# A change to a kernel

A Trainium2 kernel in raw Bass. Each change is traced through the code before it is run; then its result is given, and at the end why.

## The inputs

From the reference program:

~~~python
D_MODEL = 1024
BATCH = 1
SEQ = 256
DEPTH = 1
DEC_BATCH = 8
DEC_SEQ = 1
PAST_LEN = 2048
PAGE_SIZE = 128
HG_HEADS = 8
HG_KEY = 128
HG_VAL = D_MODEL // HG_HEADS
HG_KW = HG_HEADS * HG_KEY
HG_VW = HG_HEADS * HG_VAL
HG_CHUNK = 32
POOL_WINDOWS = (2, 4, 8, 16)
POOL_GROUPS = 4
POOL_W = D_MODEL
POOL_GW = POOL_W // POOL_GROUPS
POOL_BUF = 15
N_EXPERTS = 32
TOP_K = 4
D_FF = D_MODEL
SWIGLU_LIMIT = 7.0
SWIGLU_ALPHA = 1.702
MOE_BLOCK = 128
PLE_DIM = 256
EPS = 1e-6
IN_COLS = 2 * HG_KW + 2 * HG_VW + POOL_W + 2 * D_MODEL
kernel_name = "hgrn2_pool_gated_moe_ple_step"
_drawn_inputs = setup_inputs
def setup_inputs(seed: int = 0) -> dict:
    key = jax.random.key(seed)
    ks = iter(jax.random.split(key, 32))
    def nrm(shape, scale):
        return scale * jax.random.normal(next(ks), shape, jnp.float32)
    def gain(shape):
        return 1.0 + nrm(shape, 0.05)
    return {
        "x_prompt": nrm((BATCH, SEQ, D_MODEL), 1.0),
        "x_sample": nrm((DEC_BATCH, DEC_SEQ, D_MODEL), 1.0),
        "p_prompt": nrm((DEPTH, BATCH, SEQ, PLE_DIM), 1.0),
        "p_sample": nrm((DEPTH, DEC_BATCH, DEC_SEQ, PLE_DIM), 1.0),
        "state_hgrn": nrm((DEPTH, DEC_BATCH, HG_HEADS, HG_KEY, HG_VAL), 0.5),
        "state_pool": nrm((DEPTH, DEC_BATCH, POOL_BUF, POOL_W), 1.0),
        "g_mix": gain((DEPTH, D_MODEL)),
        "w_in": nrm((DEPTH, D_MODEL, IN_COLS), D_MODEL ** -0.5),
        "hg_lb_logits": nrm((DEPTH + 1, HG_KW), 0.1),
        "hg_norm": gain((DEPTH, HG_VAL)),
        "w_pool": nrm((DEPTH, POOL_GROUPS, POOL_GW, POOL_GW), POOL_GW ** -0.5),
        "pool_scale": gain((DEPTH, POOL_W)),
        "w_out": nrm((DEPTH, D_MODEL, D_MODEL), D_MODEL ** -0.5),
        "g_ffn": gain((DEPTH, D_MODEL)),
        "w_router": nrm((DEPTH, D_MODEL, N_EXPERTS), D_MODEL ** -0.5),
        "b_router": nrm((DEPTH, N_EXPERTS), 0.01),
        "w_gate": nrm((DEPTH, N_EXPERTS, D_MODEL, D_FF), D_MODEL ** -0.5),
        "b_gate": nrm((DEPTH, N_EXPERTS, D_FF), 0.01),
        "w_up": nrm((DEPTH, N_EXPERTS, D_MODEL, D_FF), D_MODEL ** -0.5),
        "b_up": nrm((DEPTH, N_EXPERTS, D_FF), 0.01),
        "w_down": nrm((DEPTH, N_EXPERTS, D_FF, D_MODEL), D_FF ** -0.5),
        "b_down": nrm((DEPTH, N_EXPERTS, D_MODEL), 0.01),
        "g_ple": gain((DEPTH, D_MODEL)),
        "w_ple_gate": nrm((DEPTH, D_MODEL, D_MODEL), D_MODEL ** -0.5),
        "w_ple_proj": nrm((DEPTH, PLE_DIM, D_MODEL), PLE_DIM ** -0.5),
        "g_final": gain((D_MODEL,)),
    }
def setup_inputs(seed=0):
    import zlib
    import numpy as np
    out = dict(_drawn_inputs(seed))
    spreads = {}
    factors = {'b_gate': 8.0, 'b_up': 8.0, 'b_down': 8.0, 'g_ple': 7.31}
    for name, (base, spread) in spreads.items():
        noise = np.random.default_rng([zlib.crc32(name.encode()), seed]).standard_normal(out[name].shape)
        drawn = base * np.exp(spread * noise) if base else spread * noise
        out[name] = __import__('jax').numpy.asarray(drawn.astype(out[name].dtype))
    for name, factor in factors.items():
        out[name] = (out[name] * factor).astype(out[name].dtype)
    return out
~~~

## The kernel

This version passes the check below. Parts that the changes do not touch are left out, as marked.

~~~python
from contextlib import ExitStack
import numpy as np
import concourse.bass as bass
from concourse import mybir
F32 = mybir.dt.float32
I32 = mybir.dt.int32
U32 = mybir.dt.uint32
ALU = mybir.AluOpType
ACT = mybir.ActivationFunctionType
AX_X = mybir.AxisListType.X
P = 128
D = 1024
SEQ = 256
NS = 8
T = SEQ + NS
TS = (P, P, NS)
NT = len(TS)
ORD = (2, 0, 1)
KD = D // P
H = 8
CH = 32
# ... lines 22 to 24 left out
NE = 32
TOPK = 4
CAP = 64
NBLK = -(-T // CAP)
# ... lines 29 to 33 left out
HALF = 512
PLE = 256
GRAN = 2048
NGRAN = 3 * D * D // (P * GRAN)
RING = 16
PAIRS = NE // 2
# ... lines 40 to 45 left out
def bank_jobs():
    jobs = []
# ... lines 48 to 78 left out
    jobs += [(("x1", 0, 0), 7, "v"), (("x1", 0, 1), 0, "v")]
    jobs += [(("xq", 2, 0), 1, "v"), (("xq", 0, 0), 2, "v"), (("xq", 0, 1), 5, "v")]
# ... lines 81 to 97 stand in the diff
          w_up, b_up, w_down, b_down, g_ple, w_ple_gate, w_ple_proj, g_final,
          y_prompt, y_sample, new_hgrn_prompt, new_pool_prompt, new_hgrn_sample, new_pool_sample):
    jobs = bank_jobs()
    order = {name: n for n, (name, _, _) in enumerate(jobs)}
    drainer = {name: e for name, _, e in jobs}
    drain_count, before = {}, {}
    seen, last = {"a": 0, "v": 0}, {}
    for name, bank, e in jobs:
        seen[e] += 1
        drain_count[name] = seen[e]
        before[name] = last.get(bank)
        last[bank] = name
    with ExitStack() as ctx:
        def sem(name):
            return ctx.enter_context(nc.semaphore(name))
        arena = ctx.enter_context(nc.sbuf_tensor("arena", [P, 53208], F32))
        bank = [ctx.enter_context(nc.psum_tensor(f"bank{n}", [P, HALF], F32)) for n in range(8)]
        at = [0]
        def take(floats):
            at[0] += floats
            assert at[0] <= 53208, at[0]
            return at[0] - floats
        def view(start, floats, rows=P):
            return arena[0:rows, start:start + floats]
        R = take(NGRAN * GRAN)
        X = take(3 * D)
        HT = take(KD * T)
        HG = take(5 * KD * T)
        V = take(3 * D)
# ... lines 127 to 130 left out
        ident = view(take(P), P)
# ... lines 132 to 135 left out
        BAND = take(4 * (144 + P))
# ... lines 137 to 149 left out
        br_b = view(take(NE), NE)
        gple = view(take(KD), KD)
        gmix = view(take(KD), KD)
        gffn = view(take(KD), KD)
        power = view(take(1), 1)
# ... lines 155 to 161 stand in the diff
        qk = view(take(8), 8, NS)
        def rows3(start):
            return view(start, 3 * D).rearrange("p (t d) -> p t d", t=3)
        def heads(start):
            return view(start, KD * T).rearrange("p (k t) -> p k t", k=KD)
# ... lines 167 to 201 left out
        wproj = view(V + D, 2048).rearrange("p (k n) -> p k n", k=2)
        bias_gu = view(V, HALF)
        bias_dd = view(V + HALF, HALF)
        xT_e = view(G12, D)
        y_sb = sig_sb = view(G12 + D, D)
        g_sb = actT = view(TMP, D)
        u_sb = act_sb = view(G0, D)
        comb = view(BAND, T)
# ... lines 210 to 221 left out
        lg, msk, wdn = (small(NE) for _ in range(3))
        hit = small(TOPK * NE).rearrange("p t (k e) -> p t k e", k=TOPK)
# ... lines 224 to 237 stand in the diff
        filled = sem("bank_filled")
# ... lines 239 to 243 left out
        s_x = [sem(f"x_tile{t}_loaded") for t in range(NT)]
        s_w = [sem(f"w_in_slot{n}_loaded") for n in range(NSLOT)]
        names = ("gmix pscale gffnr lbin hgn br wr wpool s0 wout bufrows bias bdown wproj gple gfin ptok").split()
        ld = {n: sem(f"{n}_loaded") for n in names}
# ... lines 248 to 275 left out
        s_half = [sem(f"first_half_of_last_piece{n}_loaded") for n in range(2)]
# ... lines 277 to 285 stand in the diff
        s_up = sem("up_sums_ready")
# ... lines 287 to 291 left out
        s_xe = sem("expert_input_ready")
        s_cT = sem("combine_matrix_in_psum")
        s_c = sem("combine_matrix_ready")
        s_aT = sem("activation_transposed")
# ... lines 296 to 303 stand in the diff
        s_h2l = sem("normalised_rows_of_last_tile_ready")
        s_early = {n: sem(f"early_piece{n}_loaded") for n in early}
# ... lines 306 to 312 stand in the diff
        s_sqf = sem("final_squares_summed")
# ... lines 314 to 320 left out
        def fill_done(ins, name):
            ins.then_inc(filled, 1)
        def wait_filled(eng, name):
            eng.wait_ge(filled, order[name] + 1)
        def wait_drained(eng, name):
            eng.wait_ge(drained[drainer[name]], drain_count[name])
        def drain_done(ins, name):
            ins.then_inc(drained[drainer[name]], 1)
        def job_bank(name):
            return bank[jobs[order[name]][1]]
        def lanes(t):
            return slice(0, TS[t])
        def toks(t):
            return slice(t * P, t * P + TS[t])
        def halves(h):
            return slice(h * HALF, (h + 1) * HALF)
        def pieces(t):
            return range(2 if t < 2 else 4)
        def cols(t, n):
            return halves(n) if t < 2 else slice(n * 256, (n + 1) * 256)
        def piece(name):
            _, t, n = name
            return job_bank(name)[:, :] if t < 2 else job_bank(name)[32 * n:32 * n + NS, 0:256]
# ... lines 344 to 351 left out
        def turned_bank(name, dst, copy):
# ... lines 353 to 355 left out
            src = job_bank(name)[:, 0:(ks_.stop - ks_.start) * n].rearrange("p (k t) -> p k t", t=n)
# ... lines 357 to 361 left out
        def _(sp):
# ... lines 363 to 427 left out
            for j in range(2):
                for one in range(2):
                    at_ = 2 * NGRAN * PER - 2 + one
                    sp.wait_ge(s_used, 2 * NGRAN * (PAIRS - PER) + at_ + 3)
                    done = s_gr[at_ % RING] if j else s_half[one]
# ... lines 433 to 443 left out
        def _(pool):
# ... lines 445 to 501 left out
            pool.dma_start(bufrows[0:NS * BUF], rows_of).then_inc(ld["bufrows"], 16)
# ... lines 503 to 507 left out
            pool.dma_start(ptok[:, 0:2, :], p_prompt[0, 0].rearrange("(t p) d -> p t d", p=P)).then_inc(ld["ptok"], 16)
            pool.dma_start(ptok[0:NS, 2, :], p_sample[0, :, 0, :]).then_inc(ld["ptok"], 16)
            wait_filled(pool, ("ypT", KD - 1))
            for r in range(4):
                rows = slice(r * NE, (r + 1) * NE)
                pool.dma_start(bias_gu[rows], (b_gate, b_up)[r // 2][0][:, halves(r % 2)]).then_inc(ld["bias"], 16)
                pool.dma_start(bias_dd[rows], b_down[0][:, halves(r % 2)]).then_inc(ld["bdown"], 16)
# ... lines 515 to 517 left out
            for r in range(4):
                rows = slice(r * NE, (r + 1) * NE)
                step(pool.tensor_copy(esel[rows].rearrange("p (e c) -> p e c", e=2),
                                      ident[rows, r * NE:r * NE + 2].unsqueeze(2).to_broadcast([NE, 2, CAP])))
            for r in range(4):
                rows = slice(r * NE, (r + 1) * NE)
                step(pool.tensor_copy(eis[rows, 0:NBLK * NE].rearrange("p (b e) -> p b e", e=NE),
# ... lines 525 to 532 stand in the diff
                for t, first, n, parts_ in ((0, 12, 1, 2), (2, 14, 3, 1), (1, 16, 4, 3)):
                    s = stat[lanes(t), first:first + 1]
                    pool.wait_ge(s_sqf, 6 * r1 + n)
                    step(pool.tensor_scalar(s, s, EPS, None, ALU.add))
                    for c in range(1, parts_):
                        more_ = stat[lanes(t), first + c:first + c + 1]
                        pool.wait_ge(s_sqf, 6 * r1 + n + c)
                        step(pool.tensor_tensor(more_, more_, s, ALU.add))
                        s = more_
                    pool.tensor_tensor(s, s, power[lanes(t)], ALU.pow).then_inc(s_fin, 1)
# ... lines 543 to 547 left out
        def _(pe):
            def begin(name):
                if before[name]:
                    wait_drained(pe, before[name])
# ... lines 552 to 799 left out
            def every_other(k):
                first = 2 * P * (k // 2) + k % 2
# ... lines 802 to 845 left out
            def rank(t, lhs, rows, s, start, stop):
                return pe.matmul(bank[4][rows, t * NE:(t + 1) * NE], lhs, msk[lanes(s), s, :], start=start, stop=stop,
                                 skip_group_check=True)
# ... lines 849 to 864 left out
            def turn_weights():
                pe.wait_ge(s_rt, 4)
                begin(("wT",))
                for t in range(NT):
                    for r in range(4):
# ... lines 870 to 890 stand in the diff
                    begin(("pT", k))
                    for t in range(NT):
                        ins = pe.transpose(job_bank(("pT", k))[:, toks(t)], ptok[lanes(t), t, k * P:(k + 1) * P],
                                           ident[lanes(t), lanes(t)])
                    fill_done(ins, ("pT", k))
            GATE, UP, AT, XG, Y, CT = bank[0:2], bank[2:4], bank[4:6], bank[6:8], bank[0:2], bank[7]
# ... lines 897 to 905 left out
            def gather_samples(halves_=range(2)):
                for k in range(4):
                    for c in halves_:
                        rows = slice(32 * c, 32 * c + NS)
# ... lines 910 to 913 left out
            def turn_half(out, src, c, signal=None):
                for j in range(4):
                    k = 4 * c + j
                    ins = pe.transpose(out[c][:, j * P:(j + 1) * P], src[:, every_other(k)], ident)
# ... lines 918 to 932 stand in the diff
                    for one in range(2):
# ... lines 934 to 944 left out
                def products(m, out, src, first, steps=range(4)):
                    for g in steps:
# ... lines 947 to 952 left out
                        if m == 0 and g == 2:
# ... lines 954 to 972 stand in the diff
                            for one in range(2):
# ... lines 974 to 993 left out
                def biases(rs, n_esel):
                    pe.wait_ge(s_esel, n_esel)
                    for r in rs:
                        rows = slice(r * NE, (r + 1) * NE)
                        pe.matmul((GATE + UP)[r][:, :], esel[rows], bias_gu[rows], start=True, stop=False,
                                  tile_position=(r * NE, 0))
                def next_gate_steps():
                    biases(range(2), i + 2)
                    for g in range(3):
                        if g != 1:
                            pe.wait_ge(s_xe, 2 * i + 3 + g // 2)
# ... lines 1005 to 1014 left out
                if opening:
                    for name in (("lg", 0), ("lg", 1), ("xq", 0, 0), ("x1", 1, 0)):
                        wait_drained(pe, name)
                    pe.wait_ge(ld["bias"], 64)
                    biases(range(4), i + 1)
# ... lines 1020 to 1047 stand in the diff
                for t in range(NT):
                    ins = pe.transpose(CT[:, toks(t)], ohw[lanes(t), t, :], ident[lanes(t), lanes(t)])
                ins.then_inc(s_cT, 1)
                products(2, Y, actT, True).then_inc(s_y, 1)
                pe.wait_ge(s_c, i + 1)
# ... lines 1053 to 1107 stand in the diff
                            if k == KD - 1:
                                fill_done(ins, ("pg" + r, t, n))
                def first_gate(ks):
# ... lines 1111 to 1120 stand in the diff
                                begin(name)
                            ins = pe.matmul(gate_piece(r, 0, half), xT[:, k, toks(0)],
                                            gran[k // 2][:, k % 2, gate_cols(0, half)],
# ... lines 1124 to 1141 stand in the diff
                gate(1, 1)
                gate(1, 2)
# ... lines 1144 to 1158 left out
            with pe.If(more > 0):
                pe.wait_ge(s_out, 64)
                pe.wait_ge(s_oh, PAIRS + 1)
                gather(range(KD))
                gather_samples()
                with pe.Fori(1, NBLK) as b:
                    with pe.Fori(0, PAIRS // PER) as q:
# ... lines 1166 to 1176 stand in the diff
            def copy_out(name, dst, src):
                wait_filled(act, name)
                drain_done(act.activation(dst, src, ACT.Copy), name)
            def turned(tag, dst, tiles=range(NT)):
# ... lines 1181 to 1186 left out
            def rms(s, n, done, lane=0):
                act.wait_ge(s_act, chain[0])
                act.activation(s, s, ACT.Sqrt, bias=eps[lane:lane + s.shape[0]], scale=1.0 / n).then_inc(done, 1)
            def sum_squares(src, dst, s):
                chain[0] += 1
                act.activation(dst, src, ACT.Square, accum_out=s).then_inc(s_act, 1)
            def squares(scratch, count, tiles=range(NT)):
                for t in tiles:
                    if count == 0:
                        act.wait_ge(s_x[t], 16)
                    else:
                        wait_drained(act, ("x1", t, pieces(t)[-1]))
# ... lines 1199 to 1218 left out
            for t in range(2):
                name = ("hT", t, 0)
                wait_filled(act, name)
                for k in range(4):
                    ins = act.activation(hT[:, k, toks(t)], job_bank(name)[:, k * P:(k + 1) * P], ACT.Copy,
                                         scale=gmix[:, k:k + 1])
# ... lines 1225 to 1308 left out
            def pool_gate(blocks):
                for c in blocks:
                    name = ("gbT", c)
                    wait_filled(act, name)
                    drain_done(act.activation(gbT[:, c, :], job_bank(name)[:, 0:T], ACT.Sigmoid), name)
# ... lines 1314 to 1320 left out
            act.activation(h2[32:32 + NS, 2, :], h2[0:NS, 2, :], ACT.Copy).then_inc(s_h2s, 1)
            squares(lambda t: h2[:, t, :], 1, (1,))
            act.wait_ge(s_rinv, 1)
            act.activation(h2[:, 1, :], x[:, 1, :], ACT.Copy, scale=stat[:, 5:6]).then_inc(s_h2l, 1)
# ... lines 1325 to 1327 left out
            def rows_in(i, c):
                act.wait_ge(s_xg, 2 * i + c + 1)
                for k in range(4 * c, 4 * c + 4):
# ... lines 1331 to 1339 stand in the diff
                act.wait_ge(s_gclip, i + 1)
                act.activation(sig_sb, g_sb, ACT.Sigmoid, scale=ALPHA).then_inc(s_gsig, 1)
                if second:
# ... lines 1343 to 1354 stand in the diff
                act.activation(comb, bank[7][:, 0:T], ACT.Copy).then_inc(s_c, 1)
                if last:
                    act.wait_ge(s_yh, 1)
                    act.activation(y_sb[:, halves(0)], bank[0][:, :], ACT.Copy).then_inc(s_yhs, 1)
                else:
                    act.wait_ge(s_y, i + 1)
                    act.activation(y_sb[:, halves(0)], bank[0][:, :], ACT.Copy).then_inc(s_ys, 1)
# ... lines 1362 to 1386 stand in the diff
                    w = gate_cols(t, n) if t < 2 else slice(0, D)
                    nth = 6 * (1 if r else 0) + (0, 3, 2)[t] + n
                    act.wait_ge(s_xfin, nth + 1)
                    if (t, n) == (0, 0):
                        act.wait_ge(s_sq3, first + 3)
                    else:
# ... lines 1393 to 1402 stand in the diff
                    gated(2, n)
# ... lines 1404 to 1414 left out
                act.activation(yout[:, 1, halves(0)], pgs[:, 1, halves(0)], ACT.Copy,
                               scale=stat[:, 18:19]).then_inc(s_yout_a, 1)
# ... lines 1417 to 1424 left out
            with act.If(more > 0):
                act.wait_ge(s_out, 64)
                rows_in(PAIRS, 0)
                rows_in(PAIRS, 1)
# ... lines 1429 to 1437 stand in the diff
            chain = [0]
# ... lines 1439 to 1442 left out
            def copy_out(name, dst, src):
                wait_filled(dve, name)
                drain_done(dve.tensor_copy(dst, src), name)
# ... lines 1446 to 1454 left out
            dve.tensor_reduce(stat[0:NS, 2:3], htok[0:NS, 2, :], AX_X, ALU.add).then_inc(s_sqs, 1)
            for t in range(NT):
# ... lines 1457 to 1459 left out
                dve.tensor_scalar(htok[lanes(t), t, :], x[lanes(t), t, :], s, None, ALU.mult).then_inc(s_rows, 1)
# ... lines 1461 to 1639 left out
            def add_to_x(tag, t, parts_=None):
                for n in parts_ or pieces(t):
                    name = (tag, t, n)
                    wait_filled(dve, name)
                    xs = x[lanes(t), t, cols(t, n)]
                    drain_done(dve.tensor_tensor(xs, piece(name), xs, ALU.add), name)
# ... lines 1646 to 1693 left out
            def logits(c, t):
                rows = slice(c, c + TS[t])
# ... lines 1696 to 1736 left out
            def first_rows_in(c):
                dve.wait_ge(s_xg, c + 1)
                dve.tensor_tensor(xT_e[:, halves(c)].rearrange("p (k c) -> p k c", k=4),
                                  bank[6 + c][:, :].rearrange("p (k c) -> p k c", k=4),
                                  gffn[:, 4 * c:4 * c + 4].unsqueeze(2).to_broadcast([P, 4, P]), ALU.mult).then_inc(s_xe, 1)
# ... lines 1742 to 1745 left out
            drain_done(dve.tensor_scalar(flag, stat[0:1, 16:17], CAP + 0.5, None, ALU.is_gt), ("rank",))
# ... lines 1747 to 1750 left out
            def pair(i, first=False, second=False, last=False):
# ... lines 1752 to 1759 left out
                for c in range(2):
                    ins = dve.tensor_scalar(g_sb[:, halves(c)], bank[c][:, :], LIMIT, None, ALU.min)
                ins.then_inc(s_gclip, 1)
                dve.wait_ge(s_gsig, i + 1)
# ... lines 1764 to 1781 stand in the diff
                ins.then_inc(s_uclip, 1)
                if not last:
# ... lines 1784 to 1786 left out
                dve.scalar_tensor_tensor(act_sb, u_sb, 1.0, g_sb, ALU.add, ALU.mult).then_inc(s_actr, 1)
                for c in range(2):
                    dve.wait_ge(s_aT, 2 * i + c + 1)
# ... lines 1790 to 1855 stand in the diff
                ins.then_inc(s_r3, 1)
                dve.wait_ge(ld["gfin"], 32 if r else 16)
                final(0, halves(0), 0)
                final(0, halves(1), 1)
# ... lines 1860 to 1863 left out
                dve.wait_ge(s_xfin, 6 * r1 + 4)
# ... lines 1865 to 1901 left out
~~~

## The check

Each version is built for the chip and then run in the instruction-level simulator with its race detector on. The run must end, and the outputs must be finite and agree with the reference within bounds. A version can fail by a data race, a semaphore race, a deadlock, NaN or inf, wrong values, a read of memory that it has not written, or a refusal by the build. The simulator fills memory that was never written with NaN and refuses most reads of bytes that still belong to an earlier tile. The race detector takes semaphore waits and drains, with what follows from them, as order. Queue order serves between TensorE's matmuls and transposes, except in the row-tile case below; on another engine it does not order a compute instruction's write after an earlier compute instruction's read, whatever the distance. It also counts as data races, when nothing orders them, two engines on one PSUM bank and 32-partition quadrant, reads included; two matmuls from different row tiles of one tiling mode into one bank and quadrant; and two Pool instructions in which different Q7 cores both read or both write the same 16 partitions, the cores being counted from each operand's start partition. A wait on an engine's compute instruction covers its earlier compute instructions. Most reads of SBUF or PSUM bytes last written under another tensor's name are refused, padding included.

## Change 1, to the kernel above

~~~diff
--- before.py
+++ after.py
@@ -81,17 +81,14 @@
     jobs += [(("x1", 1, 0), 3, "v"), (("lg", 0), 0, "v"), (("x1", 1, 1), 4, "v")]
     jobs += [(("xq", 1, 0), 6, "v"), (("xq", 1, 1), 7, "v"), (("lg", 1), 1, "v")]
     jobs += [(("rank",), 4, "v"), (("wT",), 5, "a")]
-    jobs += [(("bd", t, half), 4 + 2 * t + half, "v") for t in range(2) for half in range(2)]
-    jobs += [(("bd2", half), 4 + half, "v") for half in range(2)]
     jobs += [(("pT", k), 6 + k, "a") for k in range(2)]
+    jobs += [(("pp", 2, j), 6, "a") for j in range(4)]
+    jobs += [(("pp", t, half), 4 + half, "a") for t in range(2) for half in range(2)]
     for r in ("", "2"):
-        jobs += [(("pp" + r, t, half), 4 + half, "a") for t in range(2) for half in range(2)]
-        jobs += [(("pp" + r, 2, j), 6, "a") for j in range(4)]
-        jobs += [(("xT" + r, 0, 0), 7, "a"), (("xT" + r, 0, 1), 0, "v")]
-        jobs += [(("xT" + r, 2, 0), 1, "v"), (("xT" + r, 1, 0), 5, "a"), (("xT" + r, 1, 1), 6, "v")]
+        jobs += [(("xr" + r, t, half), (4, 0, 6)[t] + half, "v") for t in ORD[1:2] + ORD[0:1] + ORD[2:3] for half in range(2)]
         jobs += [(("pg" + r, 0, half), 2 + half, "a") for half in range(2)]
         jobs += [(("pg" + r, 2, j), 4, "a") for j in range(4)]
-        jobs += [(("pg" + r, 1, 0), 7, "a"), (("pg" + r, 1, 1), 0, "a"), (("pg" + r, 1, 2), 1, "a")]
+        jobs += [(("pg" + r, 1, n), 5 + n, "a") for n in range(3)]
     return jobs
 def build(nc, x_prompt, x_sample, p_prompt, p_sample, state_hgrn, state_pool, g_mix, w_in,
           hg_lb_logits, hg_norm, w_pool, pool_scale, w_out, g_ffn, w_router, b_router, w_gate, b_gate,
@@ -155,7 +152,8 @@
         stat = view(take(32), 32)
         eps = view(take(1), 1)
         flag = view(take(1), 1, 1).bitcast(I32)
-        fs = view(take(64), 64).rearrange("p (h b) -> p h b", h=H)
+        FS = take(64)
+        fs = view(FS, 64).rearrange("p (h b) -> p h b", h=H)
         ks = view(take(64), 64).rearrange("p (h b) -> p h b", h=H)
         ebl = view(take(64), 64).rearrange("p (h n) -> p h n", h=H)
         qk_s = view(take(64), 64).rearrange("p (h b) -> p h b", h=H)
@@ -224,14 +222,15 @@
         top, topf, exw = small(8), small(8), small(4)
         topi = small(8).bitcast(U32)
         ssum, rsum = small(1), small(1)
-        wT = view(HG + 10240, T)
+        wT = view(FS, T)
         assert small.at <= D
         ptok = view(BAND + T, 3 * PLE).rearrange("p (t d) -> p t d", t=3)
         pT = [view(MASKS, T), view(DM, T)]
-        pps = [view(HG + 8192, D), view(HG + 9216, D), view(R + 14336, D)]
+        pps = [view(X + t * D, D) for t in range(NT)]
+        xt = heads(HG + 8192)
         gfin_b = view(R + 10240, D)
         xo = rows3(R + 16384)
-        xT = heads(R + 19456)
+        xT = heads(V + HALF)
         pgs = rows3(HG)
         yout = rows3(HG + 3072)
         sq = view(TMP, D)
@@ -277,9 +276,8 @@
         s_ple = [sem(f"embedding_gate_weights{g}_loaded") for g in range(4)]
         s_yh = sem("first_half_of_last_output_in_psum")
         s_yhs = sem("first_half_of_last_output_in_sbuf")
-        s_mixh = sem("combined_half_rows_in_psum")
-        s_xh = sem("first_half_of_x_tile_has_all_experts")
-        s_xTk = sem("turned_slice_of_first_tile_ready")
+        s_xTk = sem("turned_slice_times_gain_ready")
+        s_xTg = sem("turned_x_without_last_pair_times_gain")
         s_ust = sem("pooling_rows_stored")
         s_pooled = sem("pooled_rows_ready")
         s_gate = sem("gate_sums_ready")
@@ -296,8 +294,8 @@
         s_aTs = sem("activation_transposed_in_sbuf")
         s_y = sem("expert_output_in_psum")
         s_ys = sem("expert_output_in_sbuf")
-        s_mix = sem("combined_rows_in_psum")
-        s_free23, s_free45, s_free6 = (sem(f"banks_{n}_added_to_x") for n in ("23", "45", "6"))
+        s_mix = sem("combined_slice_in_psum")
+        s_mixed = sem("combined_slice_added_to_turned_x")
         s_esel = sem("expert_selector_ready")
         s_h2s = sem("sample_rows_in_second_row_group")
         s_rinv = sem("rms_of_last_tile_ready")
@@ -306,7 +304,6 @@
         s_end = sem("experts_done")
         s_stst = sem("prompt_state_stored")
         s_dloop = sem("vector_step_in_expert")
-        s_x3 = sem("x_of_tile_has_all_experts")
         s_sq3 = sem("squares_before_gate_summed")
         s_r3 = sem("rms_before_gate_ready")
         s_xfin = sem("x_final")
@@ -525,8 +522,8 @@
                                       ident[rows, rows].unsqueeze(1).to_broadcast([NE, NBLK, NE])))
             pool.memset(eis[:, NBLK * NE:NTAB], 0.0).then_inc(s_esel, 1)
             def finish(r1):
-                for t in range(NT):
-                    pool.wait_ge(s_sq3, 3 * r1 + t + 1)
+                for n, t in enumerate((0, 2, 1)):
+                    pool.wait_ge(s_sq3, 3 * r1 + n + 1)
                     s = stat[lanes(t), 8 + t:9 + t]
                     step(pool.tensor_scalar(s, s, EPS, None, ALU.add))
                     pool.tensor_tensor(s, s, power[lanes(t)], ALU.pow).then_inc(s_r3, 1)
@@ -870,21 +867,14 @@
                         ins = pe.matmul(bank[5][r * NE:(r + 1) * NE, toks(t)], wdn[lanes(t), t, :],
                                         ident[lanes(t), lanes(t)], start=True, stop=True, tile_position=(0, r * NE))
                 fill_done(ins, ("wT",))
-            def down_biases():
-                pe.wait_ge(ld["bdown"], 64)
-                wait_drained(pe, ("wT",))
-                for t in range(2):
-                    for half in range(2):
-                        name, rows = ("bd", t, half), slice((2 * t + half) * NE, (2 * t + half + 1) * NE)
-                        begin(name)
-                        fill_done(pe.matmul(job_bank(name)[:, :], wT[rows, toks(t)], bias_dd[rows, :], start=True,
-                                            stop=True, tile_position=(rows.start, 0)), name)
-            def sample_down_biases():
-                for half in range(2):
-                    name, rows = ("bd2", half), slice(half * NE, (half + 1) * NE)
-                    begin(name)
-                    fill_done(pe.matmul(job_bank(name)[0:NS, :], wT[rows, toks(2)], bias_dd[rows, :], start=True,
-                                        stop=True, tile_position=(rows.start, 0)), name)
+            def down_bias(k):
+                rows = slice(k // 4 * NE, (k // 4 + 1) * NE)
+                pe.matmul(bank[2 + k % 4][:, 0:T], bias_dd[rows, (k % 4) * P:(k % 4 + 1) * P], wT[rows, :], start=True,
+                          stop=False, skip_group_check=True, tile_position=(rows.start, 0))
+            def turn_x1(k):
+                for t in range(NT):
+                    pe.matmul(bank[2 + k % 4][:, toks(t)], x[lanes(t), t, k * P:(k + 1) * P], ident[lanes(t), lanes(t)],
+                              start=(t == 0), stop=False, skip_group_check=True)
             def turn_embeddings():
                 pe.wait_ge(ld["ptok"], 32)
                 for k in range(2):
@@ -918,15 +908,15 @@
                     if signal and k == 0:
                         ins.then_inc(signal, 1)
                 return ins
-            def project(r, t, n):
-                name = ("pp" + r, t, n)
+            def project(t, n):
+                name = ("pp", t, n)
                 begin(name)
                 for k in range(2):
                     for j in ((n,) if t < 2 else range(4)):
-                        ins = pe.matmul(piece(("pp" + r, t, j)), pT[k][:, toks(t)], wproj[:, k, cols(t, j)],
+                        ins = pe.matmul(piece(("pp", t, j)), pT[k][:, toks(t)], wproj[:, k, cols(t, j)],
                                         start=(k == 0), stop=(k == 1))
                         if k == 1:
-                            fill_done(ins, ("pp" + r, t, j))
+                            fill_done(ins, ("pp", t, j))
             def pair(i0, n, opening=False, second=False, last=False, project_tiles=False, alone=False):
                 i = i0 + n
                 def granules(m, g, n=n):
@@ -954,19 +944,15 @@
                             pe.wait_ge(s_xe, 2 * i + 2)
                         if opening and m == 1 and g == 0:
                             turn_weights()
-                        if second and m == 1 and g == 0:
-                            pe.wait_ge(s_free45, i + 1)
-                            pe.wait_ge(s_free6, i + 1)
-                            down_biases()
-                        if second and m == 1 and g == 2:
-                            sample_down_biases()
                         if second and m == 1 and g == 3:
                             turn_embeddings()
                         if project_tiles and m == 1 and g == 0:
                             pe.wait_ge(ld["wproj"], 16)
-                            pe.wait_ge(s_free45, i + 1)
+                            pe.wait_ge(s_mixed, 8 * (i + 1))
+                            project(2, 0)
                         if project_tiles and m == 1:
-                            project("", g // 2, g % 2)
+                            for half in ((), (0,), (1, 2), (3,))[g]:
+                                project(half // 2, half % 2)
                         halved = last and (m, g) == (2, 3)
                         if halved:
                             w = [gran[(2 * NGRAN * PER - 2 + one) % RING] for one in range(2)]
@@ -1020,28 +1006,25 @@
                     pe.wait_ge(s_xe, 1)
                 elif alone:
                     pe.wait_ge(s_xe, 2 * i + 1)
-                    pe.wait_ge(s_free23, i + 1)
+                    pe.wait_ge(s_mixed, 8 * (i + 1))
                     biases(range(4), i + 1)
                 products(0, GATE, xT_e, False, range(0 if opening or alone else 3, 4)).then_inc(s_gate, 1)
                 if not (opening or alone):
-                    pe.wait_ge(s_free23, i + 1)
+                    pe.wait_ge(s_mixed, 8 * (i + 1))
                     biases(range(2, 4), i + 1)
                 products(1, UP, xT_e, False).then_inc(s_up, 1)
-                pe.wait_ge(s_free6, i + 1)
-                if last:
-                    project("", 2, 0)
-                else:
+                if project_tiles:
+                    wait_drained(pe, ("pp", 2, 3))
+                if not last:
                     if second:
                         wait_drained(pe, ("pT", 1))
                     pe.wait_ge(s_oh, i + 2)
                     gather(range(4), s_used)
                     gather_samples((0,))
                 pe.wait_ge(s_actr, i + 1)
-                pe.wait_ge(s_free45, i + 1)
+                pe.wait_ge(s_mixed, 8 * (i + 1))
                 if project_tiles:
                     wait_drained(pe, ("pp", 1, 1))
-                if second:
-                    wait_drained(pe, ("bd2", 1))
                 for c in range(2):
                     turn_half(AT, act_sb, c, s_used if last else None).then_inc(s_aT, 1)
                 pe.wait_ge(s_ohw, i + 1)
@@ -1053,55 +1036,48 @@
                 if not last:
                     gather(range(4, KD), s_used)
                     gather_samples((1,))
-                def mix_half(t, c):
-                    out = (UP, AT)[t][c][:, :] if t < 2 else bank[6][32 * c:32 * c + NS, :]
-                    return pe.matmul(out, comb[:, toks(t)], y_sb[:, halves(c)], start=True, stop=True)
-                def mix(t):
-                    for c in range(2):
-                        ins = mix_half(t, c)
-                    ins.then_inc(s_mix, 1)
-                def last_mix(t, c):
-                    ins = mix_half(t, c)
-                    if (t, c) == (2, 1):
-                        ins.then_inc(s_mix, NT)
-                    else:
-                        ins.then_inc(s_mixh, 1)
+                def mix(ks, banks):
+                    for k in ks:
+                        out = bank[banks[k]][:, 0:T]
+                        if opening:
+                            turn_x1(k)
+                        if second:
+                            down_bias(k)
+                        pe.matmul(out, y_sb[:, k * P:(k + 1) * P], comb, start=not (opening or second), stop=True,
+                                  skip_group_check=True).then_inc(s_mix, 1)
                 if last:
-                    wait_drained(pe, ("pp", 2, 3))
                     pe.wait_ge(s_yhs, 1)
-                    last_mix(0, 0)
+                    mix(range(4), (2, 3, 4, 5, 6, 7, 0, 1))
                     pe.wait_ge(s_ys, 2 * i + 2)
-                    last_mix(0, 1)
-                    finish("", last_mix)
+                    mix(range(4, KD), (2, 3, 4, 5, 6, 7, 0, 1))
+                    finish("")
                 else:
                     pe.wait_ge(s_ys, 2 * i + 2)
                     if not alone:
                         next_gate_steps()
-                    mix(0)
-                    mix(1)
-                    pe.wait_ge(s_xe, 2 * i + 3)
-                    mix(2)
-            def finish(r, mix=None):
-                first = 3 if r else 0
-                def turn(t, halves_=None):
-                    n = TS[t]
-                    for half in halves_ or range(2 if t < 2 else 1):
-                        if mix and (t, half) == (0, 0):
-                            pe.wait_ge(s_xh, 1)
-                        else:
-                            pe.wait_ge(s_x3, first + t + 1)
-                        name = ("xT" + r, t, half)
+                    if opening:
+                        for name in (("wT",), ("rank",)):
+                            wait_drained(pe, name)
+                    if second:
+                        pe.wait_ge(ld["bdown"], 64)
+                    mix(range(4), (2, 3, 4, 5))
+                    for k in range(4, KD):
+                        pe.wait_ge(s_mixed, 8 * (i + 1) + k - 3)
+                        mix((k,), (2, 3, 4, 5, 2, 3, 4, 5))
+            def finish(r):
+                blocks = NBLK if r else 1
+                def turn_back(t):
+                    pe.wait_ge(s_mixed, 8 * (blocks * PAIRS + 1))
+                    for half in range(2):
+                        name = ("xr" + r, t, half)
                         begin(name)
-                        for j, k in enumerate(range(4 * half, 4 * half + 4) if t < 2 else range(KD)):
-                            ins = pe.transpose(job_bank(name)[:, j * n:(j + 1) * n], x[0:n, t, k * P:(k + 1) * P],
-                                               ident[0:n, 0:n])
+                        for j in range(4):
+                            ins = pe.transpose(job_bank(name)[lanes(t), j * P:(j + 1) * P], xt[:, 4 * half + j, toks(t)], ident)
                         fill_done(ins, name)
                 def gate(t, half):
                     name = ("pg" + r, t, half)
                     begin(name)
                     for k in range(KD):
-                        if k % 4 == 0 and (t < 2 or k == 0):
-                            wait_drained(pe, ("xT" + r, t, k // 4))
                         for n in ((half,) if t < 2 else range(4)):
                             ins = pe.matmul(gate_piece(r, t, n), xT[:, k, toks(t)], gran[k // 2][:, k % 2, gate_cols(t, n)],
                                             start=(k == 0), stop=(k == KD - 1))
@@ -1111,10 +1087,9 @@
                     for k in ks:
                         if k % 2 == 0:
                             pe.wait_ge(s_ple[k // 2], 32 if r else 16)
-                        if k < 3:
-                            pe.wait_ge(s_xTk, first + k + 1)
-                        elif k < 5:
-                            wait_drained(pe, ("xT" + r, 0, k - 3))
+                        pe.wait_ge(s_xTk, (KD if r else 0) + k + 1)
+                        if k == 0:
+                            pe.wait_ge(s_mixed, 8 * (NBLK * PAIRS + 1) if r else 8 * PAIRS + 2)
                         for half in range(2):
                             name = ("pg" + r, 0, half)
                             if k == 0:
@@ -1124,18 +1099,11 @@
                                             start=(k == 0), stop=(k == KD - 1))
                             if k == KD - 1:
                                 fill_done(ins, name)
-                turn(0, (0,))
-                if mix:
-                    mix(1, 0)
-                turn(0, (1,))
                 first_gate(range(4))
-                if mix:
-                    mix(1, 1)
-                    mix(2, 0)
-                    mix(2, 1)
+                turn_back(0)
                 first_gate(range(4, 6))
-                turn(2)
-                turn(1)
+                turn_back(2)
+                turn_back(1)
                 first_gate(range(6, KD))
                 gate(2, 0)
                 gate(1, 0)
@@ -1166,11 +1134,6 @@
                         for n in range(PER):
                             pair(b * PAIRS + PER * q, n, alone=True)
                 pe.wait_ge(s_xe, 2 * NBLK * PAIRS + 2)
-                pe.wait_ge(s_x3, 2 * NT)
-                for t in range(2):
-                    for n in range(2):
-                        project("2", t, n)
-                project("2", 2, 0)
                 finish("2")
         @block.scalar
         def _(act):
@@ -1331,9 +1294,13 @@
                     ins = act.activation(xT_e[:, k * P:(k + 1) * P], bank[6 + c][:, (k % 4) * P:(k % 4 + 1) * P], ACT.Copy,
                                          scale=gffn[:, k:k + 1])
                 ins.then_inc(s_xe, 1)
-            def projected(r, t, n):
-                name = ("pp" + r, t, n)
+            def projected(t, n):
+                name = ("pp", t, n)
                 copy_out(name, pps[t][lanes(t), cols(t, n)], piece(name))
+            def times_gain(pairs, done):
+                act.wait_ge(s_mixed, 8 * (pairs + 1))
+                for k in range(KD):
+                    act.activation(xT[:, k, :], xt[:, k, :], ACT.Copy, scale=gple[:, k:k + 1]).then_inc(done, 1)
             def pair(i, first=False, second=False, last=False, project_tiles=False):
                 if first:
                     copy_out(("wT",), wT, bank[5][:, 0:T])
@@ -1343,12 +1310,13 @@
                     for k in range(2):
                         copy_out(("pT", k), pT[k], job_bank(("pT", k))[:, 0:T])
                 if project_tiles:
+                    for n in range(4):
+                        projected(2, n)
                     for t in range(2):
                         for n in range(2):
-                            projected("", t, n)
+                            projected(t, n)
                 if last:
-                    for j in range(4):
-                        projected("", 2, j)
+                    times_gain(PAIRS - 1, s_xTg)
                 if not last:
                     rows_in(i + 1, 0)
                 act.wait_ge(s_cT, i + 1)
@@ -1362,25 +1330,16 @@
                     rows_in(i + 1, 1)
             def finish(r):
                 first = 3 if r else 0
-                def turned_x(t):
-                    name = ("xT" + r, t, 0)
-                    wait_filled(act, name)
-                    for j in range(4):
-                        ins = act.activation(xT[:, j, toks(t)], job_bank(name)[:, j * P:(j + 1) * P], ACT.Copy,
-                                             scale=gple[:, j:j + 1])
-                        if t == 0 and j < 3:
-                            ins.then_inc(s_xTk, 1)
-                    drain_done(ins, name)
                 def sum_x(t):
-                    act.wait_ge(s_x3, first + t + 1)
-                    if t:
-                        act.wait_ge(s_sq3, first + t)
-                    act.activation(sq[lanes(t)], x[lanes(t), t, :], ACT.Square, scale=1.0 / 32,
+                    wait_drained(act, ("xr" + r, t, 1))
+                    if t != ORD[1]:
+                        act.wait_ge(s_sq3, first + (0, 2, 1)[t])
+                    act.activation(sq[lanes(t)], xo[lanes(t), t, :], ACT.Square, scale=1.0 / 32,
                                    accum_out=stat[lanes(t), 8 + t:9 + t]).then_inc(s_sq3, 1)
                 def gated(t, n):
                     name, c = ("pg" + r, t, n), (32 * n if t == 2 else 0)
                     wait_filled(act, name)
-                    act.wait_ge(s_r3, (4 if r else 0) + (1, 2, 4)[t])
+                    act.wait_ge(s_r3, (4 if r else 0) + (1, 3, 4)[t])
                     drain_done(act.activation(pgs[lanes(t), t, gate_cols(t, n)], gate_piece(r, t, n), ACT.Sigmoid,
                                               scale=stat[c:c + TS[t], 8 + t:9 + t]), name)
                 def sum_final(t, n, c):
@@ -1393,10 +1352,10 @@
                         act.wait_ge(s_sqf, nth)
                     act.activation(sq[lanes(t), w], xo[lanes(t), t, w], ACT.Square, scale=1.0 / 32,
                                    accum_out=stat[lanes(t), c:c + 1]).then_inc(s_sqf, 1)
-                turned_x(0)
-                for t in range(NT):
+                if r:
+                    times_gain(NBLK * PAIRS, s_xTk)
+                for t in (0, 2, 1):
                     sum_x(t)
-                turned_x(1)
                 gated(0, 0)
                 gated(0, 1)
                 for n in range(4):
@@ -1429,9 +1388,6 @@
                 with act.Fori(1, NBLK) as b:
                     with act.Fori(0, PAIRS) as e:
                         pair(b * PAIRS + e)
-                for t in range(NT):
-                    for n in pieces(t):
-                        projected("2", t, n)
                 finish("2")
         @block.vector
         def _(dve):
@@ -1764,18 +1720,8 @@
                 dve.tensor_tensor(g_sb, g_sb, sig_sb, ALU.mult).then_inc(s_dloop, 1)
                 if first:
                     wait_drained(dve, ("wT",))
-                    dve.memset(stat[:, 20:21], 0.0).then_inc(s_free23, 1)
-                    dve.memset(stat[:, 21:22], 0.0).then_inc(s_free6, 1)
-                    dve.memset(stat[:, 23:24], 0.0).then_inc(s_free45, 1)
+                    dve.memset(stat[:, 20:21], 0.0).then_inc(s_mixed, 8)
                     dve.wait_ge(s_esel, 1)
-                if second:
-                    for t in range(2):
-                        add_to_x("bd", t)
-                    for half in range(2):
-                        name, xs = ("bd2", half), x[0:NS, 2, halves(half)]
-                        wait_filled(dve, name)
-                        drain_done(dve.tensor_tensor(xs, job_bank(name)[0:NS, :], xs, ALU.add), name)
-                    wait_drained(dve, name)
                 dve.wait_ge(s_up, i + 1)
                 for c in range(2):
                     ins = dve.tensor_scalar(u_sb[:, halves(c)], bank[2 + c][:, :], LIMIT, -LIMIT, ALU.min, ALU.max)
@@ -1790,66 +1736,44 @@
                     dve.tensor_copy(actT[:, halves(c)], bank[4 + c][:, :]).then_inc(s_aTs, 1)
                 dve.wait_ge(s_y, i + 1)
                 dve.tensor_copy(y_sb[:, halves(1)], bank[1][:, :]).then_inc(s_ys, 2 if last else 1)
-                def add_tile(t, done):
-                    dve.wait_ge(s_mix, 3 * i + t + 1)
-                    for c in range(2):
-                        xs = x[lanes(t), t, halves(c)]
-                        src = bank[2 + 2 * t + c][:, :] if t < 2 else bank[6][32 * c:32 * c + NS, :]
-                        ins = dve.tensor_tensor(xs, src, xs, ALU.add)
-                    ins.then_inc(done, 1)
-                def add_half(t, c, done):
-                    dve.wait_ge(s_mixh, 2 * t + c + 1)
-                    xs = x[lanes(t), t, halves(c)]
-                    dve.tensor_tensor(xs, bank[2 + 2 * t + c][:, :], xs, ALU.add).then_inc(done, 1)
-                def add_last(t):
-                    if t == 2:
-                        return add_tile(2, s_free6)
-                    add_half(t, 0, s_xh)
-                    add_half(t, 1, (s_free23, s_free45)[t])
                 if last:
-                    finish("", add_last)
+                    for k in range(KD):
+                        src = bank[(2 + k) % 8][:, 0:T]
+                        dve.wait_ge(s_mix, 8 * i + k + 1)
+                        dve.wait_ge(s_xTg, k + 1)
+                        dve.scalar_tensor_tensor(xT[:, k, :], src, gple[:, k:k + 1], xT[:, k, :], ALU.mult, ALU.add)\
+                           .then_inc(s_xTk, 1)
+                        dve.tensor_tensor(xt[:, k, :], src, xt[:, k, :], ALU.add).then_inc(s_mixed, 1)
+                    finish("")
                 else:
-                    for t, done in ((0, s_free23), (1, s_free45), (2, s_free6)):
-                        add_tile(t, done)
-                    dve.wait_ge(s_free6, i + 2)
-            def finish(r, add_tile=None):
+                    for k in range(KD):
+                        src = bank[2 + k % 4][:, 0:T]
+                        dve.wait_ge(s_mix, 8 * i + k + 1)
+                        if first:
+                            ins = dve.tensor_copy(xt[:, k, :], src)
+                        else:
+                            ins = dve.tensor_tensor(xt[:, k, :], src, xt[:, k, :], ALU.add)
+                        ins.then_inc(s_mixed, 1)
+                    dve.wait_ge(s_mixed, 8 * (i + 2))
+            def finish(r):
                 r1 = 1 if r else 0
-                free = (s_free23, s_free45, s_free6)
-                def all_in(t):
-                    if add_tile:
-                        add_tile(t)
-                        if t < 2:
-                            dve.wait_ge(s_xh, t + 1)
-                        dve.wait_ge(free[t], PAIRS + 1)
-                    dve.memset(stat[:, 21 + t:22 + t], 0.0).then_inc(s_x3, 1)
-                def turned_x(t):
-                    name = ("xT" + r, t, 1 if t < 2 else 0)
-                    wait_filled(dve, name)
-                    for j, k in enumerate(range(4, KD) if t < 2 else range(KD)):
-                        ins = dve.tensor_scalar(xT[:, k, toks(t)], job_bank(name)[:, j * TS[t]:(j + 1) * TS[t]],
-                                                gple[:, k:k + 1], None, ALU.mult)
-                    drain_done(ins, name)
+                def rows_of_x(t):
+                    for half in range(2):
+                        name = ("xr" + r, t, half)
+                        wait_filled(dve, name)
+                        drain_done(dve.tensor_copy(xo[lanes(t), t, halves(half)], job_bank(name)[lanes(t), :]), name)
                 def final(t, w, n):
                     wait_drained(dve, ("pg" + r, t, n))
                     o = pgs[lanes(t), t, w]
                     step(dve.tensor_tensor(o, pps[t][lanes(t), w], o, ALU.mult))
-                    dve.tensor_tensor(xo[lanes(t), t, w], x[lanes(t), t, w], o, ALU.add).then_inc(s_xfin, 1)
+                    dve.tensor_tensor(xo[lanes(t), t, w], xo[lanes(t), t, w], o, ALU.add).then_inc(s_xfin, 1)
                 def scale(t, w, c):
                     dve.wait_ge(s_fin, 3 * r1 + (1, 3, 2)[t])
                     b = stat[lanes(t), c:c + 1]
                     dve.scalar_tensor_tensor(yout[lanes(t), t, w], xo[lanes(t), t, w], b, gfin_b[lanes(t), w],
                                              ALU.mult, ALU.mult).then_inc(s_yout, 1)
-                if add_tile:
-                    all_in(0)
-                    turned_x(0)
-                    all_in(1)
-                    all_in(2)
-                else:
-                    for t in range(NT):
-                        all_in(t)
-                    turned_x(0)
-                turned_x(2)
-                turned_x(1)
+                for t in (0, 2, 1):
+                    rows_of_x(t)
                 dve.wait_ge(s_r3, 4 * r1 + 3)
                 for c in range(1, 4):
                     ins = dve.tensor_copy(stat[32 * c:32 * c + NS, 10:11], stat[0:NS, 10:11])
~~~

### Trace

1. Hunks in order:
 - Jobs: `bd`, `bd2`, `xT`, `pp2` go; `pp` is reordered; `xr` is added; `pg` 1 moves to banks 5, 6, 7.
 - Views: `wT` to `FS`, `pps` to `X`, new `xt` at HG+8192, `xT` at V+HALF.
 - Semaphores: `s_mixed`, `s_xTg` in; `s_mixh`, `s_xh`, `s_free*`, `s_x3` out.
 - Pool `finish`: tiles 0, 2, 1.
 - PE: `down_bias`, `turn_x1`, transposed `mix`, `turn_back`, new waits.
 - ACT: `times_gain`, a `projected` loop for tile 2, `sum_x` on `xo`.
 - DVE: per-slice adds into `xt`, `rows_of_x`, in-place `final`.

2. `filled` requires PE fills in job order. The jobs run pT, pp 2 0..3, pp (0,0), (0,1), (1,0), (1,1). `project(2, 0)` runs at g=0; then `((), (0,), (1, 2), (3,))[g]` gives (0,0) at g=1, (0,1) and (1,0) at g=2, (1,1) at g=3. With ORD=(2,0,1) the xr order is 0, 2, 1, on banks 4/5, 6/7, 0/1. `finish` fills xr 0, 2, 1, then pg 0 at k=7, then pg 2, pg 1. The orders agree.

3. Views. fs, ks, ebl, qk_s take 4·64=256 floats and the next `take(8)` is qk: 264=T exactly, so `wT` fits. Could ACT overwrite a live hgrn value there? The copy waits for the wT fill, downstream of routing and of the x1 drains, hence of those values' users in the printed flow. `xt` spans HG+8192 to HG+10304, inside 10560, clear of `pgs` and `yout`, which end at HG+6144. Which earlier tenants of HG+8192 remain at the opening pair is in omitted lines; nothing printed conflicts.

4. `xT` spans V+512 to V+2624, over `bias_dd` and most of `wproj`. `times_gain` writes it in the last pair. `bias_dd` is last read in the second pair. `wproj` is last read by `project(1,1)`; ACT waits for that fill in `projected` before reaching `times_gain`, even if both flags fall on one pair. The later blocks use only `bias_gu` and the saved `pps`, so the overwrite closes.

5. `pps` overlays x. Its last reader is `turn_x1` in the opening pair; `projected` writes only after a later PE fill. Does PE see finished x in `turn_x1`? `wait_drained` on `("rank",)` covers the earlier DVE x1 additions. This closes.

6. PSUM accumulation, opening pair, k=0, bank 2: t=0 has start=True and clears the bank's bits; t=1 and t=2, start=False, land on other columns whose bits are clear and overwrite. The `y_sb`/`comb` product, start=False, then adds over 264 columns. The Trainium skill's PSUM page gives this rule: clear bits overwrite, set bits add. Shapes: [128,128] stationary and [128,264] moving give [128 features, 264 tokens].

7. Second pair: `down_bias(k)` uses rows 0:32 for k<4 and 32:64 above. The load gives row group r the half r%2, so k//4 selects the right half; `wT` carries expert weights in each group. Does the row tile clash with the full-array product in the same bank? They are different tiling modes on one queue, as with the `biases` and `products` pair. k=4 returns to bank 2 only after `s_mixed` 8(i+1)+1, so the two row tiles do not overlap there.

8. `s_mixed` starts at 8 from the memset. Pair 0: PE waits 8; DVE adds k=0..7, reaching 16. PE's k=4 waits 9, k=7 waits 12, freeing banks 2 to 5 in turn. Middle pair 7: PE waits 64 before UP, DVE `s_mix` waits are 57 to 64, and the end wait is 72. Last pair 15: start 128, end 136. Loop pair 16 waits 136. After 80 pairs the value is 648=8·81, which `finish("2")` asks for. Before each of its own waits on `s_mixed` PE has issued every slice whose add that wait counts, so no cycle appears.

9. Last pair banks (2,3,4,5,6,7,0,1). Banks 2/3 were consumed before `s_actr`; 4/5 before `s_aTs`; 6 held the gathered rows, waited through `s_xe`; 7 held CT, waited through `s_c`; 0 and 1 are Y, covered by `s_yhs` and `s_ys`. The first four slices read only the first y half, so `s_yhs` alone suffices.

10. `times_gain(PAIRS-1)` waits 128 and reads `xt` slice k while DVE may be ready to add. DVE first waits `s_xTg` k+1, then updates `xT`, then `xt`: both hazards close. ACT needs only pair 14's total, so it does not block on pair 15. The operand is legal: one PSUM input with SBUF gain and SBUF `xT`.

11. `first_gate` waits `s_xTk` k+1 and, at k=0, 8·16+2=130, which means banks 2 and 3 are fully read. `turn_back` waits 136, so every other bank is free. In round two ACT raises `s_xTk` from 8 to 16, after the first round through the `s_mixed` chain, so no early wait can meet those increments. Banks 6/7 for xr2 are covered by `s_xe` 2·80+2.

12. `xo` at R+16384 lies in ring slots 12 and 13. For the last pair these carry granules 44 and 45 of the down weights if PER is 2 (its line is left out); in any case all weight products precede the xr fills on PE. `rows_of_x` writes afterwards. `gran[0..3]` and `gfin_b` lie elsewhere.

13. Can `final` overwrite `xo` before ACT sums it? It waits for a pg drain, which ACT issues after all three `sum_x`, and a wait covers earlier ACT work. DVE reading its own earlier `xo` copy is ordered through xr drain, `s_sq3`, Pool, then `s_r3` 3. Counts: `sum_x` waits 1 for tile 2 and 2 for tile 1; Pool produces 0, 2, 1; DVE's copies give 4. `gated` thresholds (1,3,4) ask 3 for tile 1 and 4 for the replicated tile 2. All match.

14. New pg banks: bank 4 waits for xr (0,0), bank 5 for xr (0,1), banks 6 and 7 for xr (2,·), through `begin`. `gate_piece`'s body is left out; it should follow the job table.

15. No fault stands in the printed lines. The riskiest access is `xT` and `xt` being shared by ACT and DVE in the last pair, closed by `dve.wait_ge(s_xTg, k + 1)`. Residual doubt lies in the omitted tenants of HG+8192. The forecast is a pass.

Verdict before the run: it passes the check (chance of passing: 77 in 100).

### Result

The version passed the check. It also gave the right result on a Trainium2 chip.

## Why change 1 passed

A near version deadlocked:

~~~text
DeadlockException: Deadlock detected!
simulate(): machine quiescent with 23 timeline(s) still parked — deadlock:
  core 0 I-1066: parked on SemWait { wait: SyncWait { sync_type: semaphore, id: 214, ant_name: Some("squares_before_gate_summed"), wait_mode: sem_ge_imm, wait_value: Some(1), wait_reg: None }, receive_overhead_ns: 35 }
  core 0 I-3565: parked on SemWait { wait: SyncWait { sync_type: semaphore, id: 203, ant_name: Some("combined_slice_added_to_turned_x"), wait_mode: sem_ge_imm, wait_value: Some(138), wait_reg: None }, receive_overhead_ns: 12 }
[cut]
~~~

From that version to this one:

~~~diff
--- before.py
+++ after.py
@@ -1090,5 +1090,5 @@
                         pe.wait_ge(s_xTk, (KD if r else 0) + k + 1)
                         if k == 0:
-                            pe.wait_ge(s_mixed, 8 * (blocks * PAIRS if r else PAIRS + 1) + 2)
+                            pe.wait_ge(s_mixed, 8 * (NBLK * PAIRS + 1) if r else 8 * PAIRS + 2)
                         for half in range(2):
                             name = ("pg" + r, 0, half)
~~~

The most fragile count is the extra wait before the first gate product: `pe.wait_ge(s_mixed, 8 * (NBLK * PAIRS + 1) if r else 8 * PAIRS + 2)`.

PAIRS is 16. `s_mixed` gets 8 from the memset in the first pair and 8 per pair, so it is 128 when the last pair's adds begin and 136 when they end. The wait asks for 130: two slices of the last pair added, so banks 2 and 3, which the first gate overwrites, have been read. `s_xTk` alone is not enough at k=0, since it rises before the add that reads the same bank into `xt`.

The near version wrote `8 * (blocks * PAIRS if r else PAIRS + 1) + 2`, or 8·17+2 = 138 in the first round. No first-round increment lifts the count above 136, so PE parks for ever; the message prints 138 on that semaphore. `turn_back(0)` comes after it in PE order, so the `xr` fills, the DVE copies and ACT's `sum_x` never happen. The wait for `squares_before_gate_summed` 1 is then likely Pool's in `finish`.

The rule comes from code and message: a wait must not exceed the increments that can come before it. In the second round the first 8 and 80 pairs of 8 give 648, exactly the value asked.

The trace in hindsight. Step 8 counted `s_mixed` to 136 and 648, and step 11 set 130 against it; recounted, both hold, and together they close the near version's fault. The final step named the shared `xT` and `xt` as riskiest, a real hazard that is closed, though the near run broke on the gate wait.

Step 3 left the earlier tenants of HG+8192 open and step 14 relied on the unseen `gate_piece`; the pass shows no fault from either in the run made. Step 12 named granules on the condition that PER is 2, but did not rest on it. Step 7 closed the row-tile question by the difference of tiling modes, which is how the check words that race, with `biases` and `products` as a likeness.

To carry over. When separate bank counters are merged into one running count, add up the initial credit and the increments per pair, and check that each new wait lies no higher than the total reachable before it, yet high enough to cover the banks about to be overwritten.
